# A change to a kernel

A Trainium2 kernel in Tile. Each change is traced through the code before it is run; then its result is given, and at the end why.

## The inputs

From the reference program:

~~~python
D_MODEL = 1024
BATCH = 1
SEQ = 256
DEPTH = 2
GRID_W = 64
CTX_LEN = 256
N_GROUPS = 4
GROUP_W = D_MODEL // 4
MIX_W = 4 * GROUP_W
SUB_W = GROUP_W // N_GROUPS
CHUNK = 128
POOL_WINDOWS = (2, 4, 8, 16)
MLA_HEADS = 4
QK_NOPE = 64
QK_ROPE = 32
V_HEAD = 64
QK_HEAD = QK_NOPE + QK_ROPE
Q_LORA = 3 * D_MODEL // 16
KV_LORA = D_MODEL // 8
ROPE_BASE = 10000.0
Q_BLOCK = 128
D_FF = 7 * D_MODEL // 2
N_EXPERTS = 8
TOP_K = 2
N_ADA = 6
EPS = 1e-6
N_DENSE = (DEPTH + 1) // 2
N_MOE = DEPTH // 2
OFF_A = 0
OFF_B = OFF_A + 2 * GROUP_W
OFF_CQ = OFF_B + GROUP_W
OFF_CKV = OFF_CQ + Q_LORA
OFF_CKR = OFF_CKV + KV_LORA
OFF_D = OFF_CKR + QK_ROPE
IN_W = OFF_D + GROUP_W
kernel_name = 'hybrid_parallel_groups_dit_block'
_drawn_inputs = setup_inputs
def setup_inputs(seed: int = 0) -> dict:
    key = jax.random.key(seed)
    ks = iter(jax.random.split(key, 40))
    def nrm(shape, scale):
        return jax.random.normal(next(ks), shape, jnp.float32) * scale
    def gain(shape, noise=0.02):
        return 1.0 + nrm(shape, noise)
    D = D_MODEL
    return {
        'x': nrm((BATCH, SEQ, D), 1.0),
        'c': nrm((BATCH, D), 1.0),
        'ctx': nrm((BATCH, CTX_LEN, D), 1.0),
        'c_ctx': nrm((D,), 1.0),
        'ada_w': nrm((DEPTH, D, N_ADA * D), 0.5 * D ** -0.5),
        'ada_b': nrm((DEPTH, N_ADA * D), 0.02),
        'norm1_g': gain((DEPTH, D)),
        'w_in': nrm((DEPTH, D, IN_W), D ** -0.5),
        'gmlp_norm_g': gain((DEPTH, GROUP_W)),
        'spatial_w': nrm((DEPTH, N_GROUPS, CHUNK, CHUNK), CHUNK ** -0.5),
        'spatial_b': gain((DEPTH, N_GROUPS, CHUNK)),
        'pool_w': nrm((DEPTH, N_GROUPS, SUB_W, SUB_W), SUB_W ** -0.5),
        'pool_scale': gain((DEPTH, GROUP_W), 0.1),
        'q_norm_g': gain((DEPTH, Q_LORA)),
        'w_uq': nrm((DEPTH, Q_LORA, MLA_HEADS * QK_HEAD), Q_LORA ** -0.5),
        'kv_norm_g': gain((DEPTH, KV_LORA)),
        'w_ukv': nrm((DEPTH, KV_LORA, MLA_HEADS * (QK_NOPE + V_HEAD)), KV_LORA ** -0.5),
        'qk_q_g': gain((DEPTH, QK_HEAD)),
        'qk_k_g': gain((DEPTH, QK_HEAD)),
        'fourier_w': nrm((DEPTH, GROUP_W, GROUP_W), GROUP_W ** -0.5),
        'w_out': nrm((DEPTH, MIX_W, D), MIX_W ** -0.5),
        'norm2_g': gain((DEPTH, D)),
        'ffn_w_gate': nrm((N_DENSE, D, D_FF), D ** -0.5),
        'ffn_w_up': nrm((N_DENSE, D, D_FF), D ** -0.5),
        'ffn_w_down': nrm((N_DENSE, D_FF, D), D_FF ** -0.5),
        'router_w': nrm((N_MOE, D, N_EXPERTS), D ** -0.5),
        'moe_w_gate': nrm((N_MOE, N_EXPERTS, D, D_FF), D ** -0.5),
        'moe_w_up': nrm((N_MOE, N_EXPERTS, D, D_FF), D ** -0.5),
        'moe_w_down': nrm((N_MOE, N_EXPERTS, D_FF, D), D_FF ** -0.5),
    }
def setup_inputs(seed=0):
    import zlib
    import numpy as np
    out = dict(_drawn_inputs(seed))
    spreads = {}
    factors = {'ctx': 5.045,
     'norm1_g': 4.306,
     'gmlp_norm_g': 8.0,
     'spatial_b': 8.0,
     'pool_scale': 2.672,
     'q_norm_g': 8.0,
     'kv_norm_g': 8.0,
     'qk_q_g': 8.0,
     'qk_k_g': 8.0,
     'norm2_g': 3.465}
    for name, (base, spread) in spreads.items():
        noise = np.random.default_rng([zlib.crc32(name.encode()), seed]).standard_normal(out[name].shape)
        drawn = base * np.exp(spread * noise) if base else spread * noise
        out[name] = jnp.asarray(drawn.astype(out[name].dtype))
    for name, factor in factors.items():
        out[name] = (out[name] * factor).astype(out[name].dtype)
    return out
~~~

## The kernel

This version passes the check below. Parts that the changes do not touch are left out, as marked.

~~~python
from contextlib import ExitStack
import numpy as np
import concourse.bass as bass
import concourse.bacc as bacc
import concourse.tile as tile
from concourse import mybir
from concourse.bass_utils import run_bass_kernel_spmd
F32 = mybir.dt.float32
F32R = mybir.dt.float32r
I32 = mybir.dt.int32
AF = mybir.ActivationFunctionType
ALU = mybir.AluOpType
AX = mybir.AxisListType
PSUM = bass.MemoryType.PSUM
D = 1024
T = 256
KT = 8
FF = 3584
NCH = 14
# ... lines 20 to 24 left out
for _n, _w in (("ident", 128), ("ones", 1), ("sel", 8), ("neghalf", 8), ("tri", 128), ("iota", 128), ("iota64", 128),
# ... lines 26 to 31 left out
for _n, _w in (("n1g", 8), ("n2g", 8), ("adab", 48), ("gmlp", 2), ("pscale", 2), ("qg", 2), ("kvg", 1)):
# ... lines 33 to 42 left out
def _consts():
# ... lines 44 to 46 left out
    put("ident", np.eye(128))
# ... lines 48 to 54 left out
    put("cs256", np.concatenate([np.cos(ang[:, 0::2]), np.sin(ang[:, 0::2]), np.cos(ang[:, 1::2]),
# ... lines 56 to 65 left out
    cosf = np.stack([cos, cos], axis=2).reshape(2, 128, 32)
    sinf = np.stack([-sin, sin], axis=2).reshape(2, 128, 32)
    put("cos", cosf.transpose(1, 0, 2).reshape(128, 64))
    put("sin", sinf.transpose(1, 0, 2).reshape(128, 64))
# ... lines 70 to 75 left out
    put("invc", ic.transpose(1, 0, 2).reshape(128, 512))
    e = np.arange(8)
    put("lt8", (e[None, :] < e[:, None]).astype(np.float32).reshape(1, 64))
    put("neghalf", -0.5)
    return c
def _pt(v):
    return v.reshape(-1, 128).T
def _layout(i):
    a = {}
    a["cst"] = _consts()
    a["cT"] = np.stack([_pt(i["c"][0]), _pt(i["c_ctx"])], axis=2).reshape(128, 16)
    tok = np.concatenate([i["x"][0], i["ctx"][0]], axis=0)
    a["xT"] = tok.reshape(2, 256, 8, 128).transpose(0, 3, 2, 1).reshape(2, 128, 2048)
    for l in range(2):
# ... lines 90 to 97 left out
        ps("adab", _pt(i["ada_b"][l]))
# ... lines 99 to 104 left out
        kv = i["w_ukv"][l].reshape(128, 4, 2, 64).transpose(0, 2, 1, 3).reshape(128, 512)
# ... lines 106 to 110 left out
        pb("ws", i["spatial_w"][l].transpose(2, 0, 1).reshape(128, 512))
        bs = np.repeat(i["spatial_b"][l].reshape(2, 2, 1, 128), 64, axis=2).reshape(2, 128, 128)
        pb("bs", bs.transpose(1, 0, 2).reshape(128, 256))
# ... lines 114 to 117 left out
        pb("wp", wp.reshape(128, 256))
        pb("wf", i["fourier_w"][l].reshape(2, 128, 256).transpose(1, 0, 2).reshape(128, 512))
        if l == 1:
            pb("rw", i["router_w"][0].reshape(8, 128, 8).transpose(1, 0, 2).reshape(128, 64))
# ... lines 122 to 126 left out
        cat = np.concatenate(cols, axis=1)
        wi = np.empty((5, 128, 2048), np.float32)
        cat = cat.reshape(8, 128, 5, 256)
        for u in range(5):
            c5 = cat[:, :, u]
            if u < 3:
                wi[u] = c5.reshape(8, 128, 2, 128).transpose(1, 2, 0, 3).reshape(128, 2048)
            else:
                wi[u] = c5.transpose(1, 0, 2).reshape(128, 2048)
        a[f"win{l}"] = wi
        a[f"wcq{l}"] = w[:, 768:896].reshape(8, 128, 128).transpose(1, 0, 2).reshape(128, 1024)
        w = i["w_out"][l]
        if l == 0:
            w = w.reshape(8, 128, 4, 2, 128).transpose(2, 1, 3, 0, 4)
# ... lines 141 to 147 stand in the diff
        o = np.empty((n, NCH, 3, 128, 2048), np.float32)
        if fm:
            for q, w in enumerate((g, u)):
                w = w.reshape(n, 8, 128, NCH, 2, 128).transpose(0, 3, 2, 4, 1, 5)
                o[:, :, q] = w.reshape(n, NCH, 128, 2048)
        else:
            w = np.stack([g, u]).reshape(2, n, 2, 4, 128, NCH, 256).transpose(1, 5, 2, 4, 3, 0, 6)
            o[:, :, :2] = w.reshape(n, NCH, 2, 128, 2048)
        o[:, :, 2] = d.reshape(n, NCH, 2, 128, 1024).transpose(0, 1, 3, 2, 4).reshape(n, NCH, 128, 2048)
        return o.reshape(n * NCH * 3, 128, 2048)
# ... lines 158 to 160 left out
def build(tc, I, out):
    nc = tc.nc
    V, S, G, PE = nc.vector, nc.scalar, nc.gpsimd, nc.tensor
# ... lines 164 to 169 left out
    sm, sm_close = pool("sm", bufs=4, side="left")
    wps = []
    turns = {"raw": 0, "split": 0, "unit": 0}
    def weights(name, nraw, nw):
        wps.append((*pool(name, bufs=2, side="left"), nraw, nw))
# ... lines 175 to 184 left out
    def raw_unit(src, n=2048):
        turns["unit"] += 1
        i = turns["unit"] % (len(more) + sum(w[2] for w in wps))
        if i < len(more):
            r = more[i]()
            if isinstance(r, list):
                for k, h in enumerate(r):
                    nc.sync.dma_start(h, src[:, k * 1024:k * 1024 + 1024])
                return r
        else:
            wp, bufs = ring("raw")
            r = wp.tile([128, n], F32, tag="raw", bufs=bufs, name="raw")
        newest[:] = [nc.sync.dma_start(r, src).ins]
        return r
    def split(r):
        wp, bufs = ring("split")
        hi = wp.tile([128, 1024], F32R, tag="wh", bufs=bufs, name="wh")
        S.activation(hi, r, AF.Copy)
        lo = wp.tile([128, 1024], F32R, tag="wl", bufs=bufs, name="wl")
        V.tensor_tensor(out=lo, in0=r, in1=hi.bitcast(F32), op=ALU.subtract)
        return hi, lo
    def halves(src, n=2048):
        r = raw_unit(src, n)
        return [split(h) for h in (r if isinstance(r, list) else [r[:, a:a + 1024] for a in range(0, n, 1024)])]
    def mm3(o, wh, wl, rh, rl, start, stop, **kw):
        PE.matmul(o, wh, rh, start=start, stop=False, **kw)
        PE.matmul(o, wh, rl, start=False, stop=False, **kw)
        PE.matmul(o, wl, rh, start=False, stop=stop, **kw)
    def hilo(hi, lo, src):
        S.activation(hi, src, AF.Copy)
        V.tensor_tensor(out=lo, in0=src, in1=hi.bitcast(F32), op=ALU.subtract)
# ... lines 216 to 224 left out
    nc.sync.dma_start(cT, I["cT"])
    nc.sync.dma_start(cst[:, :early], I["cst"][:, :early])
    nc.sync.dma_start(prs[0], I["prs0"])
    def load_prb(l):
        prb[l] = per.tile([128, NPRB], F32, tag="prb", name=f"prb{l}")
        nc.sync.dma_start(prb[l], I[f"prb{l}"])
    def ps_(l, n, a=0, w=1):
        return prs[l][:, PRS[n][0] + a:PRS[n][0] + a + w]
    def pb_(l, n):
        return prb[l][:, PRB[n][0]:PRB[n][1]]
    ident = C("ident")
    ones = C("ones")
    ada = [per.tile([128, 48, 2], F32, name=f"ada{l}") for l in range(2)]
    c32 = per.tile([128, 8, 32], F32, name="c32")
    V.memset(c32, 0.0)
    S.activation(c32[:, :, 0:2], cT, AF.Silu)
    def adav(l, j, kt, s):
        return ada[l][:, j * 8 + kt, s:s + 1]
# ... lines 243 to 245 left out
    def temps(name, **bufs):
        nonlocal tp_close, tq_close
        if tp_close is not None:
            tp_close()
            tq_close()
        tq, tq_close = pool(name + "q", bufs=1, side="right")
        tm, tp_close = pool(name, bufs=1, side="right")
        NB.update(bufs)
        tp.update({k: tq if k in ("t1", "t2") else tm for k in bufs})
    def t8(name, dt=F32R, shape=(128, 8, 256)):
        return a8.tile(list(shape), dt, tag="a8", name=name)
    def tt(tag, name, shape, dt=F32):
        return tp[tag].tile(list(shape), dt, tag=tag, bufs=NB[tag], name=name)
    def t4(name, shape=(128, 4, 256)):
        return tt("t4", name, shape)
    def t3(name):
        return tt("t3", name, (128, 2, 4, 96))
    def t2(name, shape=(128, 2, 256), dt=F32):
        return tt("t2", name, shape, dt)
    def t1(name, shape=(128, 256)):
        return tt("t1", name, shape)
    def ta(name, shape=(128, 256)):
        return tt("ta", name, shape)
# ... lines 269 to 302 stand in the diff
        r = sm.tile([128, 8], F32, tag="rs", bufs=12, name="rs")
        G.tensor_tensor(out=r[:, :n], in0=ms[:, :n], in1=C("neghalf", 0, n), op=ALU.pow)
        return r
    def stats(*ss):
        n = len(ss)
        ps = PS()
        for kt in range(8):
            j = kt % 4
            for i, s in enumerate(ss):
                sq = t1("sq")
                S.activation(sq, xs[s][:, kt], AF.Square)
                PE.matmul(ps[32 * j:32 * j + 32, i * 256:i * 256 + 256], ones.to_broadcast([128, 32]), sq, start=kt < 4 and i == 0,
                          stop=kt >= 4 and i == n - 1, tile_position=(0, 32 * j), skip_group_check=True)
        sb = t2("ssb", (128, 512))
        S.activation(sb[:, :n * 256], ps[:, :n * 256], AF.Copy)
        pt = PS()
        for t in range(2 * n):
            PE.matmul(pt[:, t:t + 1], sb[:, t * 128:t * 128 + 128], C("sel", 0, 1), start=True, stop=True)
        r = rstd(pt[:, :2 * n], 2 * n, D)
        R = []
        for i in range(n):
            pr = PS()
            for t in range(2):
                PE.transpose(pr[:, t * 128:t * 128 + 128], r[:, 2 * i + t:2 * i + t + 1].to_broadcast([128, 128]), ident)
            R.append(tt("R", "R", (128, 256)))
            S.activation(R[i], pr[:, :256], AF.Copy)
        return R if n > 1 else R[0]
    def modulate(l, n, jsh, jsc, s, R, kts, hi, lo=None):
        a, w = kts[0], len(kts)
        g = sm.tile([128, 8], F32, tag="gs", bufs=6, name="gs")
        V.scalar_tensor_tensor(g[:, :w], ada[l][:, jsc * 8 + a:jsc * 8 + a + w, s], 1.0, ps_(l, n, a, w), op0=ALU.add,
                               op1=ALU.mult)
        for i, kt in enumerate(kts):
            t_ = t1("nm")
            V.scalar_tensor_tensor(t_, xs[s][:, kt], g[:, i:i + 1], R, op0=ALU.mult, op1=ALU.mult)
            sh = adav(l, jsh, kt, s)
            S.activation(hi[:, kt], t_, AF.Identity, bias=sh)
            if lo is not None:
                V.scalar_tensor_tensor(lo[:, kt], t_, sh, hi[:, kt].bitcast(F32), op0=ALU.add, op1=ALU.subtract)
    ALL = list(range(8))
    def fm(w, xhl, n=256, kts=range(8), ps=None):
        ps = PW() if ps is None else ps
        last = len(xhl) - 1
# ... lines 346 to 351 left out
    def tm(ws, xhl):
        pss = [PW() for _ in xhl]
# ... lines 354 to 365 left out
    def kv_in(l, st, ps_ckv, ps_g1, c0):
        st.ckvg = ta("ckvg")
        S.activation(st.ckvg, ps_ckv[:, c0:c0 + 256], AF.Copy, scale=ps_(l, "kvg"))
        sq = ta("ckvs")
        S.activation(sq, ps_ckv[:, c0:c0 + 256], AF.Square)
        st.g1 = ta("g1")
        V.tensor_copy(st.g1[64:96], ps_g1[64:96, c0:c0 + 256])
        ss = PS()
# ... lines 374 to 376 left out
        kp = PS()
        st.k = t3("k")
        for t in range(2):
            PE.transpose(kp[:, 32 * t:32 * t + 32], st.g1[64:96, t * 128:t * 128 + 128], ident[64:96, 64:96])
        for t in range(2):
            V.tensor_copy(st.k[:, t, :, 64:96], kp[:, None, 32 * t:32 * t + 32].to_broadcast([128, 4, 32]))
    def q_in1(l, st, ps_g1, c0):
        st.cq1s = ta("cq1s", (64, 256))
        S.activation(st.cq1s, ps_g1[:64, c0:c0 + 256], AF.Square)
        st.cq1g = ta("cq1g", (64, 256))
        V.tensor_scalar(st.cq1g, ps_g1[:64, c0:c0 + 256], ps_(l, "qg", 1)[:64], None, op0=ALU.mult)
    def q_in0(l, st, ps_cq, c0):
        sq = ta("cq0s")
        S.activation(sq, ps_cq[:, c0:c0 + 256], AF.Square)
        st.cq0g = ta("cq0g")
        S.activation(st.cq0g, ps_cq[:, c0:c0 + 256], AF.Copy, scale=ps_(l, "qg", 0))
        ss = PS()
# ... lines 394 to 397 left out
    def headnorm(z, g, rope):
        zf = z.rearrange("p t h d -> p (t h) d")
        sq = t3("hsq").rearrange("p t h d -> p (t h) d")
        S.activation(sq, zf, AF.Square)
        ss = sm.tile([128, 8], F32, tag="hss", name="hss")
        V.tensor_reduce(out=ss, in_=sq, axis=AX.X, op=ALU.add)
        r = rstd(ss, 8, 96)
        V.tensor_tensor(out=zf, in0=zf, in1=r[:, :, None].to_broadcast([128, 8, 96]), op=ALU.mult)
        V.tensor_tensor(out=zf, in0=zf, in1=g[:, None, :].to_broadcast([128, 8, 96]), op=ALU.mult)
        if rope:
            for t in range(2):
# ... lines 409 to 413 left out
                w = ta("rp", (128, 4, 32))
                w4 = w.rearrange("p h (a b f) -> p h a b f", a=2, b=2)
                for b in range(2):
                    V.tensor_tensor(out=w4[:, :, :, b, :], in0=z4[:, :, :, 1 - b, :],
                                    in1=s4[:, None, :, b, :].to_broadcast([128, 4, 2, 8]), op=ALU.mult)
                V.tensor_tensor(out=zr, in0=zr, in1=co[:, None, :].to_broadcast([128, 4, 32]), op=ALU.mult)
                V.tensor_tensor(out=zr, in0=zr, in1=w, op=ALU.add)
    def head_t(z, name, scale=1.0):
        dst = t4(name, (96, 4, 256))
        for h2 in range(2):
            ps = PS()
            pv = ps.rearrange("p (h t) -> p h t", h=2)
            for h in range(2):
                for t in range(2):
                    PE.transpose(pv[:96, h, t * 128:t * 128 + 128], z[:, t, 2 * h2 + h, :], ident)
            S.activation(dst[:, 2 * h2:2 * h2 + 2, :], pv[:96], AF.Copy, scale=scale)
        return dst
    def kv_up(l, st, rope):
        r, k = st.kr, st.k
        st.v = tt("v", "v", (128, 2, 256))
        for t in range(2):
            ps = PS()
            PE.matmul(ps, st.ckvg[:, t * 128:t * 128 + 128], pb_(l, "wukv"), start=True, stop=True)
            S.activation(k[:, t, :, :64], ps[:, :256].rearrange("p (h d) -> p h d", h=4), AF.Copy,
# ... lines 438 to 441 left out
    def q_up(l, st, rope):
        r = st.qr
        q = t3("q")
        for t in range(2):
            ps = PS()
            PE.matmul(ps[:, :384], st.cq0g[:, t * 128:t * 128 + 128], pb_(l, "wuq0"), start=True, stop=False)
            PE.matmul(ps[:, :384], st.cq1g[:, t * 128:t * 128 + 128], pb_(l, "wuq1")[:64], start=False, stop=True)
            S.activation(q[:, t].rearrange("p h d -> p (h d)"), ps[:, :384], AF.Copy, scale=r[:, t:t + 1])
        headnorm(q, pb_(l, "gq"), rope)
        st.qT = head_t(q, "qT", SCALE)
    def attend(st, keys):
        nk = 2 * len(keys)
        pts = {}
        def soft(h, t):
            sc = PSC()
            for i, ks in enumerate(keys):
                PE.matmul(sc[:, i * 256:i * 256 + 256], st.qT[:, h, t * 128:t * 128 + 128], ks.kT[:, h, :],
                          start=True, stop=True)
            m = sm.tile([128, 6], F32, tag="mx", bufs=6, name="mx")
            V.tensor_reduce(out=m[:, 0:1], in_=sc[:, :nk * 128], axis=AX.X, op=ALU.max, negate=True)
            p = tb("p")
            S.activation(p[:, :nk * 128], sc[:, :nk * 128], AF.Exp, bias=m[:, 0:1], accum_out=m[:, 1:2])
            V.reciprocal(m[:, 2:3], m[:, 1:2])
            V.tensor_scalar(p[:, :nk * 128], p[:, :nk * 128], m[:, 2:3], None, op0=ALU.mult)
            tr = PTR()
            for k in range(nk):
                PE.transpose(tr[:, k * 128:k * 128 + 128], p[:, k * 128:k * 128 + 128], ident)
            pts[h] = tb("pt", (128, 4, 128))
            S.activation(pts[h][:, :nk], tr.rearrange("p (k q) -> p k q", k=4)[:, :nk], AF.Copy)
        def soft2(pr, t):
            sc = PSC()
            for j in range(2):
                PE.matmul(sc[:, j * 256:j * 256 + 256], st.qT[:, 2 * pr + j, t * 128:t * 128 + 128],
                          keys[0].kT[:, 2 * pr + j, :], start=True, stop=True)
            m = sm.tile([128, 6], F32, tag="mx", bufs=6, name="mx")
            V.tensor_reduce(out=m[:, 0:2], in_=sc.rearrange("p (j k) -> p j k", j=2), axis=AX.X, op=ALU.max,
                            negate=True)
            p = tb("p")
            for j in range(2):
                a = slice(j * 256, j * 256 + 256)
                S.activation(p[:, a], sc[:, a], AF.Exp, bias=m[:, j:j + 1], accum_out=m[:, 2 + j:3 + j])
            V.reciprocal(m[:, 4:6], m[:, 2:4])
            p2 = p.rearrange("p (j k) -> p j k", j=2)
            V.tensor_tensor(out=p2, in0=p2, in1=m[:, 4:6, None].to_broadcast([128, 2, 256]), op=ALU.mult)
            tr = PTR()
            for k in range(4):
                PE.transpose(tr[:, k * 128:k * 128 + 128], p[:, k * 128:k * 128 + 128], ident)
            pt = tb("pt", (128, 4, 128))
            S.activation(pt.rearrange("p k q -> p (k q)"), tr, AF.Copy)
# ... lines 491 to 503 left out
        for pr in range(2):
            for t in range(2):
                if nk == 2:
                    steps.append(lambda pr=pr, t=t: (soft2(pr, t), mix(pr, t)))
                    continue
                steps.append(lambda pr=pr, t=t: soft(2 * pr, t))
                steps.append(lambda pr=pr, t=t: (soft(2 * pr + 1, t), mix(pr, t)))
# ... lines 511 to 527 left out
    def gate_mix(l, st):
        ss = sm.tile([128, 2], F32, tag="vss", name="vss")
        for t in range(2):
            S.activation(t1("vsq"), st.va[:, t], AF.Square, accum_out=ss[:, t:t + 1])
# ... lines 532 to 536 left out
        for b in range(2):
            ps = PS()
# ... lines 539 to 543 left out
            y = t1("ya", (128, 2, 128))
            V.scalar_tensor_tensor(y, ps[:, :256].rearrange("p (t c) -> p t c", t=2), ps_(l, "gmlp", b),
                                   bs[:, b, None, :].to_broadcast([128, 2, 128]), op0=ALU.mult, op1=ALU.add)
# ... lines 547 to 549 left out
    def pool_mix(l, st):
        z = st.z
        inv = C("invc").rearrange("p (b t) -> p b t", b=2)
        s2 = t2("s2", (128, 2, 272))
        s4 = t2("s4", (128, 2, 272))
        s8 = s2[:, 1]
        V.tensor_tensor(out=s2[:, :, 1:272], in0=z[:, :, 0:271], in1=z[:, :, 1:272], op=ALU.add)
        V.tensor_tensor(out=s4[:, :, 2:271], in0=s2[:, :, 1:270], in1=s2[:, :, 3:272], op=ALU.add)
        d = t2("df")
        V.tensor_tensor(out=d[:64, 0], in0=s2[:64, 0, 8:264], in1=inv[:64, 0], op=ALU.mult)
        V.tensor_tensor(out=d[64:, 0], in0=s4[64:, 0, 8:264], in1=inv[64:, 0], op=ALU.mult)
        V.tensor_tensor(out=s8[:, 4:269], in0=s4[:, 1, 2:267], in1=s4[:, 1, 6:271], op=ALU.add)
        V.tensor_tensor(out=d[64:, 1], in0=s8[64:, 4:260], in1=s8[64:, 12:268], op=ALU.add)
        V.tensor_tensor(out=d[64:, 1], in0=d[64:, 1], in1=inv[64:, 1], op=ALU.mult)
        V.tensor_tensor(out=d[:64, 1], in0=s8[:64, 8:264], in1=inv[:64, 1], op=ALU.mult)
        V.tensor_tensor(out=d, in0=d, in1=z[:, :, 8:264], op=ALU.subtract)
        wpl = pb_(l, "wp").rearrange("p (b d) -> p b d", b=2)
        for b in range(2):
            ps = PS()
            PE.matmul(ps[:, :256], wpl[:, b, :], d[:, b], start=True, stop=True)
            sc = ps_(l, "pscale", b)
            S.activation(st.mh[:, 2 + b], ps[:, :256], AF.Copy, scale=sc)
            V.scalar_tensor_tensor(st.ml[:, 2 + b], ps[:, :256], sc, st.mh[:, 2 + b].bitcast(F32), op0=ALU.mult,
                                   op1=ALU.subtract)
    def fourier_in(st, pz):
        zd = st.zd = t2("zd")
        z0 = t1("z0")
        S.activation(z0, pz[:, :256], AF.Copy)
        V.tensor_tensor(out=zd[:, 0], in0=z0, in1=pz[:, 256:], op=ALU.add)
        V.tensor_tensor(out=zd[:, 1], in0=z0, in1=pz[:, 256:], op=ALU.subtract)
    def fourier_mix(l, st):
        cs = C("cs256").rearrange("p (t f) -> p t f", t=2)
        y = t2("fy")
        for b in range(2):
            ps = PS()
            for t in range(2):
                PE.matmul(ps[:, t * 256:t * 256 + 256], st.zd[:, t, b * 128:b * 128 + 128], cs[:, t, :], start=True, stop=True)
            a = t2("fa", (128, 2, 128, 2))
            S.activation(a, ps.rearrange("p (r c j) -> p c j r", r=2, c=2), AF.Copy)
            p2 = PS()
# ... lines 590 to 593 left out
        for b in range(2):
            ps = PS()
# ... lines 596 to 598 left out
    def wout(l, s, st):
        def step(u):
            for m, w in enumerate(halves(I[f"wout{l}"][u])):
                d = 2 * u + m
                ps = PW()
# ... lines 604 to 607 left out
                V.scalar_tensor_tensor(x, ps[:, :256], adav(l, 2, d, s), x, op0=ALU.mult, op1=ALU.add)
        return [lambda u=u: step(u) for u in range(4)]
    KORD = [6, 7, 0, 1, 2, 3, 4, 5]
    def u_out(st, b, ps, c0):
        if b == 0:
            st.u = t2("u")
        S.activation(st.u[:, b], ps[:, c0:c0 + 256], AF.Gelu_apprx_tanh)
    def v_out(st, ps):
        st.va = t2("va")
        S.activation(st.va.rearrange("p t f -> p (t f)"), ps, AF.Gelu_apprx_tanh)
    def z_out(st, b, ps, c0):
        if b == 0:
            st.z = t2("z", (128, 2, 272))
            V.memset(st.z[:, :, 0:8], 0.0)
            V.memset(st.z[:, :, 264:272], 0.0)
        V.tensor_copy(st.z[:, b, 8:264], ps[:, c0:c0 + 256])
# ... lines 624 to 630 stand in the diff
    pq, pq_close = pool("pq0", bufs=1, space=PSUM)
    PB = lambda: pb.tile([128, 512], F32, tag="b", name="b")
    turn = [0]
    def PS():
        turn[0] += 1
        return PB() if turn[0] % 5 > 2 else pq.tile([128, 512], F32, tag="b0", bufs=3, name="b0")
    PSC = PTR = lambda: PS()
    PW = lambda: pq.tile([128, 512], F32, tag="w", bufs=3, name="w")
    x_, c_ = St(), St()
    for s in (0, 1):
        nc.sync.dma_start(xs[s], I["xT"][s])
    big = lambda: [t8("adaw", F32, (128, 2048))]
    adaw[0] = ada0_load(0, big())
    adaw[4] = ada0_load(4, big())
    rw0 = t8("rw0", F32, (128, 2048))
    nc.sync.dma_start(rw0, I["win0"][0])
    adaw[1] = ada0_load(1, [t4("adaw", (128, 1024)) for _ in range(2)])
    for u in (5, 2, 6):
        adaw[u] = ada0_load(u)
    adaw[3] = ada0_load(3, [t2("adaw", (128, 512)) for _ in range(4)])
    adaw[7] = ada0_load(7, [tt(k, "adaw", (128, 512)) for k in ("v", "v", "tb", "tb")])
    R = stats(0, 1)
    ada0_unit(0)
    ada0_unit(4)
    xhl = [(t8("xh0"), t8("xl0")), (t8("xh1"), t8("xl1"))]
    for a in range(4):
        if a:
            with tc.high_priority():
                ada0_unit(a)
                ada0_unit(4 + a)
        for s in (1, 0):
            modulate(0, "n1g", 0, 1, s, R[s], [2 * a, 2 * a + 1], *xhl[s])
        if a == 0:
            ws = [split(rw0[:, 0:1024]), split(rw0[:, 1024:2048])]
            pckv, pg1 = PW(), PW()
        fm(ws[0], xhl, kts=[2 * a, 2 * a + 1], ps=pckv)
        fm(ws[1], xhl, kts=[2 * a, 2 * a + 1], ps=pg1)
    nc.sync.dma_start(cst[:, early:], I["cst"][:, early:])
    load_prb(0)
    def w0_u():
        for b, w in enumerate(halves(I["win0"][1])):
# ... lines 672 to 674 left out
    def w0_v():
        pv = tm(halves(I["win0"][3]), xhl)
        v_out(x_, pv[0])
        v_out(c_, pv[1])
    def w0_z():
        pz = [fm(w, xhl) for w in halves(I["win0"][2])]
# ... lines 681 to 683 left out
    def w0_d():
        pd = tm(halves(I["win0"][4]), xhl)
        fourier_in(x_, pd[0])
        fourier_in(c_, pd[1])
    kv_in(0, c_, pckv, pg1, 256)
    kv_in(0, x_, pckv, pg1, 0)
    kv_up(0, c_, False)
    for st, c0 in ((x_, 0), (c_, 256)):
        q_in1(0, st, pg1, c0)
    pcq = fm(halves(I["wcq0"], 1024)[0], xhl)
    kv_up(0, x_, True)
# ... lines 695 to 703 stand in the diff
    new_mix(c_)
    w_ = wout(0, 0, x_)
    merge([lambda: fourier_mix(0, c_), w_[0], lambda: gate_mix(0, c_)] + w_[1:] + [lambda: pool_mix(0, c_)],
          attend(c_, [c_]))
    fhl = (t8("fh"), t8("fl"))
    modulate(0, "n2g", 3, 4, 0, stats(0), ALL, *fhl)
    for f in wout(0, 1, c_):
# ... lines 711 to 717 stand in the diff
        nc.sync.dma_start(r, src)
        return r
    nc.sync.dma_start(prs[1], I["prs1"])
# ... lines 721 to 745 stand in the diff
        def down(c, hh, hl):
            for m, wd in enumerate(halves(I["ffn"][3 * c + 2])):
                for d in range(8):
                    a = slice(d * 128, d * 128 + 128)
                    o = acc[d // 2][:, (d % 2) * 256:(d % 2) * 256 + 256]
                    last = c == NCH - 1 and m == 1
                    first = c == 0 and m == 0 and d % 2 == 0
                    mm3(o, wd[0][:, a], wd[1][:, a], hh[m], hl[m], first, last and d % 2 == 1,
                        skip_group_check=True)
        prev = None
        for c in range(NCH):
            for f in extra.get(c, []):
                f()
            rg = raw_unit(I["ffn"][3 * c])
            ru = raw_unit(I["ffn"][3 * c + 1])
            hh, hl = [], []
            for m in range(2):
# ... lines 763 to 771 left out
                hh.append(fp.tile([128, 256], F32R, tag="hh", bufs=3, name="hh"))
                hl.append(fp.tile([128, 256], F32R, tag="hl", bufs=3, name="hl"))
# ... lines 774 to 777 left out
        down(NCH - 1, *prev)
        for d in range(8):
            x = xs[s][:, d]
            V.scalar_tensor_tensor(x, acc[d // 2][:, (d % 2) * 256:(d % 2) * 256 + 256], adav(0, 5, d, s), x,
                                   op0=ALU.mult, op1=ALU.add)
    fc = []
    def norm2_c():
        fc.extend((t8("fh"), t8("fl")))
        modulate(0, "n2g", 3, 4, 1, stats(1), ALL, *fc)
    ex0 = {c: [] for c in range(NCH)}
# ... lines 788 to 794 stand in the diff
    load_prb(1)
    x1, c1 = St(), St()
    xhl = []
    def l1_norm():
        xhl.append((t8("xh"), t8("xl")))
        modulate(1, "n1g", 0, 1, 0, stats(0), ALL, *xhl[0])
    def l1_kv():
        new_mix(x1)
        ws = halves(I["win1"][0])
        pckv, pg1 = fm(ws[0], xhl), fm(ws[1], xhl)
# ... lines 805 to 807 left out
    def l1_q():
        pcq = fm(halves(I["wcq1"], 1024)[0], xhl)
        q_in0(1, x1, pcq, 0)
        q_up(1, x1, True)
    def l1_f():
        fourier_in(x1, tm(halves(I["win1"][4]), xhl)[0])
        fourier_mix(1, x1)
    def l1_u():
        for b, w in enumerate(halves(I["win1"][1])):
            u_out(x1, b, fm(w, xhl), 0)
    def l1_v():
        v_out(x1, tm(halves(I["win1"][3]), xhl)[0])
        gate_mix(1, x1)
    def l1_z():
        for b, w in enumerate(halves(I["win1"][2])):
# ... lines 823 to 825 left out
    for c, f in ((0, l1_norm), (3, l1_kv), (4, l1_q)):
        ex1[c].append(f)
    for u in range(8, 24):
        ex1[u - 10 if u > 11 else u - 8].append(lambda u=u: ada1_unit(u))
# ... lines 830 to 835 left out
    TB = lambda name, shape: te.tile(list(shape), F32, tag="tb", name=name)
# ... lines 837 to 840 left out
    def PS():
        turn[0] += 1
        return PSC() if turn[0] % 2 else PTR()
    chain = PS
# ... lines 845 to 849 left out
    PW = fill
    def filler(f):
        def run():
            nonlocal PS
            PS = fill
            f()
            PS = chain
        return run
    chl = [tuple(t8(n, F32R, (128, 8, 258)) for n in ("xh", "xl"))]
    ch, cl = chl[0]
    gc = sm.tile([128, 8], F32, tag="gc", bufs=1, name="gc")
    V.scalar_tensor_tensor(gc, ada[1][:, 8:16, 1], 1.0, ps_(1, "n1g", 0, 8), op0=ALU.add, op1=ALU.mult)
    hilo(ch[:, :, 256:258], cl[:, :, 256:258], ada[1][:, 0:8, 1:2].to_broadcast([128, 8, 2]))
    for kt in range(8):
        g = gc[:, kt:kt + 1]
        S.activation(ch[:, kt, :256], xs[1][:, kt], AF.Copy, scale=g)
# ... lines 866 to 869 left out
    ws = halves(I["win1"][0])
    PW = chain
    pg1, pckv = fm(ws[1], chl, 258), fm(ws[0], chl, 258)
    PW = fill
    cc = [t1("cc") for _ in range(2)]
    for b, (ps, a, z) in enumerate(((pckv, 0, 128), (pg1, 64, 96))):
        V.tensor_tensor(out=cc[b][a:z], in0=ps[a:z, :256], in1=Rc[a:z], op=ALU.mult)
        V.tensor_scalar(cc[b][a:z], cc[b][a:z], ps[a:z, 256:257], None, op0=ALU.add)
# ... lines 878 to 883 left out
    def wout1(u, m, kt):
        if not wacc:
            wacc.extend(pq.tile([128, 512], F32, tag=f"acc{i}", name=f"acc{i}") for i in range(4))
        if m == 0:
            wraw[u] = raw_unit(I["wout1"][u])
# ... lines 889 to 893 left out
    def masks(gm, slots, numbers="iota"):
# ... lines 895 to 898 left out
    g2 = sm.tile([128, 8], F32, tag="g2", bufs=1, name="g2")
    V.scalar_tensor_tensor(g2, ada[1][:, 32:40, 0], 1.0, ps_(1, "n2g", 0, 8), op0=ALU.add, op1=ALU.mult)
    rw = pb_(1, "rw").rearrange("p (k e) -> p k e", k=8)
    V.tensor_tensor(out=c32[:, :, 0:8], in0=rw, in1=g2[:, :, None].to_broadcast([128, 8, 8]), op=ALU.mult)
    ps = fill()
    for kt in range(8):
        PE.matmul(ps[:, 0:8], adav(1, 3, kt, 0).to_broadcast([128, 128]), rw[:, kt], start=kt == 0, stop=kt == 7)
    shl = sm.tile([128, 8], F32, tag="shl", bufs=1, name="shl")
    V.tensor_copy(shl, ps[:, 0:8])
    spares = [t8("spare", F32, (128, 2048)) for _ in range(NPRE)]
# ... lines 909 to 912 left out
    for i in range(NPRE + 1):
        first[i] = old() if i == 2 else spares[i - (i > 2)]
        nc.sync.dma_start(first[i], I["moe"][i])
# ... lines 916 to 919 left out
    PW = PS
# ... lines 921 to 924 left out
    hT = t8("hT", F32)
    NHT = 4
    ps = PS()
    for d in range(8):
        x = xs[0][:, d]
        xlast = V.scalar_tensor_tensor(x, wacc[d // 2][:, (d % 2) * 256:(d % 2) * 256 + 256], adav(1, 2, d, 0), x,
                                       op0=ALU.mult, op1=ALU.add).ins
        sq = t1("sq")
# ... lines 933 to 937 left out
        PE.matmul(o[:, :256], ones.to_broadcast([128, 32]), sq, start=d < 4, stop=False, tile_position=(0, 32 * j),
                  skip_group_check=True)
        PE.matmul(o[:, 256:], c32[:, d, :], x, start=False, stop=d >= 4, tile_position=(0, 32 * j),
                  skip_group_check=True)
    sb = t2("ssb", (128, 512))
    sbi = S.activation(sb, ps, AF.Copy).ins
    ps = PS()
    for t in range(2):
        PE.matmul(ps[:, t:t + 1], sb[:, t * 128:t * 128 + 128], C("sel", 0, 1), start=True, stop=True)
    R = rstd(ps[:, :2], 2, D)
    pt = PS()
    for t in range(2):
        PE.matmul(pt[:, t * 8:8 + t * 8], sb[:, 256 + t * 128:384 + t * 128], C("sel"), start=True, stop=True)
    with tc.issue_after(sbi):
        for d in range(NHT, 8):
            S.activation(hT[:, d], xs[0][:, d], AF.Copy, scale=g2[:, d:d + 1])
    rt = sm.tile([128, 2, 16], F32, bufs=1, name="rt")
    L = sm.tile([128, 2, 8], F32, tag="L", bufs=1, name="L")
    for t in range(2):
        V.scalar_tensor_tensor(L[:, t], pt[:, t * 8:8 + t * 8], R[:, t:t + 1], shl, op0=ALU.mult, op1=ALU.add)
    la = L[:, :, None, :].to_broadcast([128, 2, 8, 8])
    lb = L[:, :, :, None].to_broadcast([128, 2, 8, 8])
    gt = t1("gt", (128, 2, 8, 8))
    eq = t1("eq", (128, 2, 8, 8))
    V.tensor_tensor(out=gt, in0=la, in1=lb, op=ALU.is_gt)
    V.tensor_tensor(out=eq, in0=la, in1=lb, op=ALU.is_equal)
    lt8 = C("lt8").rearrange("p (e j) -> p e j", e=8)
    V.tensor_tensor(out=eq, in0=eq, in1=lt8[:, None].to_broadcast([128, 2, 8, 8]), op=ALU.mult)
    V.tensor_tensor(out=gt, in0=gt, in1=eq, op=ALU.add)
    gate, slot = rt[:, :, 0:8], rt[:, :, 8:16]
    sel = sm.tile([128, 2, 8], F32, tag="sel", bufs=1, name="sel")
    selr = sm.tile([128, 2, 8], F32, tag="selr", bufs=1, name="selr")
    V.tensor_reduce(out=sel, in_=gt, axis=AX.X, op=ALU.add)
    V.tensor_scalar(selr, sel, 1.5, None, op0=ALU.is_lt)
    pp = PS()
    PE.matmul(pp[:, 0:16], C("tri"), selr.rearrange("p t e -> p (t e)"), start=True, stop=False)
    PE.matmul(pp[:, 8:16], ones.to_broadcast([128, 128]), selr[:, 0], start=False, stop=True)
    V.tensor_scalar(slot, selr, -1e4, 1e4, op0=ALU.mult, op1=ALU.add)
    V.tensor_tensor(out=slot, in0=slot, in1=pp[:, :16].rearrange("p (t e) -> p t e", t=2), op=ALU.add)
    gm0 = t2("gm", (128, 2, 1, 128))
    last_mask = masks(gm0, [[slot[:, t, 0:1] for t in range(2)]])
    ht = t8("ht", F32, (128, 2, 1024))
    for t in range(2):
        for k4 in range(2):
            ps = fill()
            for k in range(4):
                PE.transpose(ps[:, k * 128:k * 128 + 128], hT[:, k4 * 4 + k, t * 128:t * 128 + 128], ident)
            a = slice(k4 * 512, k4 * 512 + 512)
            if k4:
                V.tensor_scalar(ht[:, t, a], ps, R[:, t:t + 1], None, op0=ALU.mult)
            else:
                S.activation(ht[:, t, a], ps, AF.Copy, scale=R[:, t:t + 1])
    NR = NE - 1
    cap = sm.tile([128, 8], F32, tag="cap", bufs=1, name="cap")
    slr = sm.tile([128, 4, NR], F32, tag="slr", bufs=1, name="slr")
    cnti = sm.tile([128, 2], I32, tag="cnti", bufs=1, name="cnti")
    ordi = sm.tile([128, NR], I32, tag="ordi", bufs=1, name="ordi")
    with tc.issue_after(last_mask):
        mxl = sm.tile([128, 2, 4], F32, tag="mxl", bufs=1, name="mxl")
        V.tensor_reduce(out=mxl[:, :, 0], in_=L, axis=AX.X, op=ALU.max)
        V.tensor_tensor(out=L, in0=L, in1=mxl[:, :, 0:1].to_broadcast([128, 2, 8]), op=ALU.subtract)
        S.activation(gate, L, AF.Exp)
        V.tensor_tensor(out=gate, in0=gate, in1=selr, op=ALU.mult)
        V.tensor_reduce(out=mxl[:, :, 1], in_=gate, axis=AX.X, op=ALU.add)
        V.reciprocal(mxl[:, :, 2], mxl[:, :, 1])
        V.tensor_tensor(out=gate, in0=gate, in1=mxl[:, :, 2:3].to_broadcast([128, 2, 8]), op=ALU.mult)
        cnt = sm.tile([128, 8], F32, tag="cnt", bufs=1, name="cnt")
        pp = PS()
        for t in range(2):
            PE.matmul(pp[:, 0:8], ones.to_broadcast([128, 128]), selr[:, t], start=t == 0, stop=t == 1)
        V.tensor_copy(cnt, pp[:, 0:8])
        r3 = [128, NR, NR]
        ca = cnt[:, None, 1:8].to_broadcast(r3)
        cb = cnt[:, 1:8, None].to_broadcast(r3)
        rg = t1("rg", tuple(r3))
        re_ = t1("rq", tuple(r3))
        V.tensor_tensor(out=rg, in0=ca, in1=cb, op=ALU.is_gt)
        V.tensor_tensor(out=re_, in0=ca, in1=cb, op=ALU.is_equal)
        V.tensor_tensor(out=re_, in0=re_, in1=lt8[:, 1:8, 1:8], op=ALU.mult)
        V.tensor_tensor(out=rg, in0=rg, in1=re_, op=ALU.add)
        rk = sm.tile([128, NR], F32, tag="rk", bufs=1, name="rk")
        V.tensor_reduce(out=rk, in_=rg, axis=AX.X, op=ALU.add)
        pm = t1("pm", tuple(r3))
        V.tensor_tensor(out=pm, in0=rk[:, None, :].to_broadcast(r3), in1=C("iota", 0, NR)[:, :, None].to_broadcast(r3),
                        op=ALU.is_equal)
        V.tensor_tensor(out=rg, in0=pm, in1=C("iota", 1, 8)[:, None, :].to_broadcast(r3), op=ALU.mult)
        V.tensor_reduce(out=rk, in_=rg, axis=AX.X, op=ALU.add)
        V.tensor_copy(ordi, rk)
        r4 = [128, 4, NR, NR]
        pg = t1("pg", tuple(r4))
        V.tensor_tensor(out=pg, in0=rt.rearrange("p t (a e) -> p (t a) e", a=2)[:, :, None, 1:8].to_broadcast(r4),
                        in1=pm[:, None].to_broadcast(r4), op=ALU.mult)
        V.tensor_reduce(out=slr, in_=pg, axis=AX.X, op=ALU.add)
        V.memset(cap[:, 0:1], 128.0)
        V.tensor_scalar(cap[:, 1:8], pm[:, 0], 64.0, 64.0, op0=ALU.mult, op1=ALU.add)
        V.tensor_tensor(out=cnt, in0=cnt, in1=cap, op=ALU.subtract)
        cmx = sm.tile([128, 2], F32, tag="cmx", bufs=1, name="cmx")
        V.tensor_reduce(out=cmx[:, 0:1], in_=cnt, axis=AX.X, op=ALU.max)
        V.tensor_scalar(cnti[:, 0:1], cmx[:, 0:1], 512.0, None, op0=ALU.add)
# ... lines 1037 to 1040 left out
    def PS():
        turn[0] += 1
        return pq.tile([128, 512], F32, tag="tr", bufs=2, name="b") if turn[0] % 2 else pq.tile([128, 512], F32, tag="b", name="b")
    def slots_of(st, gm, gates):
        st.gT = gp.tile([128, 256], F32R, tag="gT", name="gT")
        st.g = sm.tile([128, 1], F32, tag="sg", bufs=8, name="sg")
        ps = PS()
        for t in range(2):
            PE.transpose(ps[:, t * 128:t * 128 + 128], gm[t], ident)
        for t in range(2):
            PE.matmul(ps[:, 256:257], gm[t], gates[t], start=t == 0, stop=t == 1)
        S.activation(st.gT, ps[:, :256], AF.Copy)
# ... lines 1053 to 1057 left out
    def prep_full(slots, gates, gm=None):
        st = St()
        if gm is None:
            gm = t2("gm", (128, 2, 1, 128))
            masks(gm, [slots])
        gm = [gm[:, t, 0] for t in range(2)]
        e = t8("ef", F32R, (128, 2, 8, 128))
        for k4 in range(2):
            ps = PS()
            gather(gm, range(4 * k4, 4 * k4 + 4), ps, 128)
            for k in range(4):
                kt = 4 * k4 + k
                sh = adav(1, 3, kt, 0)
                S.activation(e[:, 0, kt], ps[:, k * 128:k * 128 + 128], AF.Identity, bias=sh)
                V.scalar_tensor_tensor(e[:, 1, kt], ps[:, k * 128:k * 128 + 128], sh, e[:, 0, kt].bitcast(F32), op0=ALU.add,
# ... lines 1073 to 1076 left out
    def prep_small(ranks):
        n = len(ranks)
        gm = t8("gms", F32, (128, 2, n, 128))
        masks(gm, [[slr[:, 2 * t + 1, r:r + 1] for t in range(2)] for r in ranks], "iota64")
        es = t8("es", F32, (128, 8, n, 64))
        for kt in range(8):
            ps = PS()
# ... lines 1084 to 1088 left out
        for i, r in enumerate(ranks):
# ... lines 1090 to 1092 left out
            sts.append(st)
# ... lines 1094 to 1096 left out
    def unit_at(e, u):
        if isinstance(e, int):
            return I["moe"][e * NCH * 3 + u]
        return I["moe"][bass.ds(e * (NCH * 3) + u, 1)].rearrange("a p f -> p (a f)")
    def split_unit(e, u):
        if isinstance(e, int) and e == 0 and u in first:
            r = first[u]
            ws = []
            for a in (0, 1024):
                nsplit[0] += 1
                with ExitStack() as st:
# ... lines 1108 to 1110 left out
                    ws.append(split(r[:, a:a + 1024]))
            return ws
        return halves(unit_at(e, u))
    def full(st, e):
        yd = []
        def down(c, g):
# ... lines 1117 to 1119 left out
            for m in range(2):
                PE.transpose(pt[:, m * 128:m * 128 + 128], g[:, m * 128:m * 128 + 128], ident)
            hhl = t2("hhl", (128, 2, 256), F32R)
# ... lines 1123 to 1130 left out
        def chunk(c):
# ... lines 1132 to 1139 left out
            g = t1("sg")
# ... lines 1141 to 1144 left out
            prev.append(g)
            if c == NCH - 1:
                down(c, prev.pop())
                st.y = t8("y", F32R, (128, 2, 1024))
                for q in range(2):
                    a = slice(q * 512, q * 512 + 512)
                    S.activation(st.y[:, 0, a], yd[q], AF.Copy, scale=st.g)
# ... lines 1152 to 1155 left out
    def add_to(d, ps):
        x = xs[0][:, d]
        V.scalar_tensor_tensor(x, ps, adav(1, 5, d, 0), x, op0=ALU.mult, op1=ALU.add)
    def scatter_full(st):
        for d2 in range(4):
            ps = PS()
# ... lines 1162 to 1168 left out
    def small(st, e, last=False):
        yd = []
        def down(c, g):
            if not yd:
                yd.append(pq.tile([128, 512], F32, tag="ys", name="ys"))
            pt = pq.tile([128, 512], F32, tag="tr", bufs=2, name="tr")
            for m in range(2):
                PE.transpose(pt[:, m * 64:m * 64 + 64], g[64:, m * 128:m * 128 + 128], ident[64:, 64:])
            h = t1("hs", (128, 128))
            V.tensor_copy(h, pt[:, :128])
            r = raw_unit(unit_at(e, c * 3 + 2))
            rs = r if isinstance(r, list) else [r[:, 0:1024], r[:, 1024:2048]]
            for m in range(2):
                for q in range(2):
                    PE.matmul(yd[0][64 * q:64 * q + 64, :], h[:, m * 64:m * 64 + 64], rs[m][:, q * 512:q * 512 + 512],
                              start=c == 0 and m == 0, stop=c == NCH - 1 and m == 1, tile_position=(0, 64 * q))
        prev = []
        def chunk(c):
            ps = pq.tile([128, 512], F32, tag="gu", bufs=2, name="gu")
            for hf in range(2):
                r = raw_unit(unit_at(e, c * 3 + hf))
                rs = r if isinstance(r, list) else [r[:, 0:1024], r[:, 1024:2048]]
                for k in range(4):
                    kt = 4 * hf + k
                    for q in range(2):
                        a = (k % 2) * 512 + q * 256
                        PE.matmul(ps[64 * q:64 * q + 64, :256], st.e[:, kt], rs[k // 2][:, a:a + 256], start=kt == 0,
# ... lines 1196 to 1278 left out
def kernel(**inputs):
# ... lines 1280 to 1282 left out
    I = {}
    for k, a in arrays.items():
        I[k] = nc.dram_tensor(f"in_{k}", a.shape, F32, kind="ExternalInput").ap()
# ... lines 1286 to 1291 left out
~~~

## The check

Each version is built for the chip and then run in the instruction-level simulator with its race detector on. The run must end, and the outputs must be finite and agree with the reference within bounds. A version can fail by a data race, a semaphore race, a deadlock, NaN or inf, wrong values, a read of memory that it has not written, or a refusal by the build. The simulator fills memory that was never written with NaN and refuses most reads of bytes that still belong to an earlier tile. Tile gives a tile its slot at its first write; tiles of one tag take their slots in the order in which the code first writes them, while other ready work may be reordered; a deadlock over slots is found when the kernel is built.

## Change 1, to the kernel above

~~~diff
--- before.py
+++ after.py
@@ -141,7 +141,9 @@
         else:
             w = w.reshape(4, 2, 128, 1024)[[3, 0, 1, 2]].transpose(0, 2, 1, 3)
         a[f"wout{l}"] = w.reshape(4, 128, 2048)
-    a["ada0"] = i["ada_w"][0].reshape(8, 128, 24, 256).transpose(2, 1, 0, 3).reshape(24, 128, 2048)
+    a["ada0"] = np.concatenate(
+        [i["ada_w"][0][:, :2048].reshape(8, 128, 8, 256).transpose(2, 1, 0, 3).reshape(8, 128, 2048),
+         i["ada_w"][0][:, 2048:].T.reshape(16, 2, 128, 1024).transpose(0, 2, 1, 3).reshape(16, 128, 2048)])
     a["ada1"] = i["ada_w"][1].T.reshape(24, 2, 128, 1024).transpose(0, 2, 1, 3).reshape(24, 128, 2048)
     def units(g, u, d, fm):
         n = g.shape[0]
@@ -269,34 +271,38 @@
     def tb(name, shape=(128, 512)):
         return TB(name, shape)
     adaw = {}
-    aw = None
     def ada0_load(u, tiles=None):
         if tiles is None:
-            if u < 20:
-                tiles = [raw_unit(I["ada0"][u])] if u < 8 or u % 2 else [aw]
-            else:
-                tiles = [ada_raw(I["ada0"][u])]
-            load = u > 7 and u < 20 and u % 2 == 0
+            tiles = [raw_unit(I["ada0"][u])]
         else:
-            load = True
-        n = 2048 // len(tiles)
-        if load:
+            n = 2048 // len(tiles)
             for i, t in enumerate(tiles):
                 nc.sync.dma_start(t, I["ada0"][u][:, i * n:i * n + n])
+        n = 2048 // len(tiles)
         return [t[:, a:a + 256] for t in tiles for a in range(0, n, 256)]
     def ada0_unit(u):
-        r = adaw[u] if u in adaw else ada0_load(u)
-        ps = PS() if u < 8 else PW()
+        r = adaw[u]
+        ps = PS()
         for kt in range(8):
             j = kt % 4
             PE.matmul(ps[32 * j:32 * j + 32, :256], c32[:, kt, :], r[kt],
                       start=kt < 4, stop=kt >= 4, tile_position=(0, 32 * j))
-        sb = (ta if u < 8 else t1)("adasb")
+        sb = ta("adasb")
         S.activation(sb, ps[:, :256], AF.Copy)
         for m in range(2):
             PE.matmul(ps[:, 256 + 2 * m:258 + 2 * m], sb[:, m * 128:m * 128 + 128], C("sel", 0, 2), start=True, stop=True)
         V.tensor_tensor(out=ada[0][:, 2 * u:2 * u + 2, :], in0=ps[:, 256:260].rearrange("p (m i) -> p m i", m=2),
                         in1=ps_(0, "adab", 2 * u, 2)[:, :, None].to_broadcast([128, 2, 2]), op=ALU.add)
+    def ada_cols(l, u, src, n):
+        r = src.rearrange("p (m k) -> p m k", m=2)
+        e = V if l == 0 else V
+        for m in range(2):
+            for i in range(n):
+                j = r[:, m] if i == n - 1 else tt("jk", "junk", (128, 1024))
+                e.scalar_tensor_tensor(j, r[:, m], 1.0, cb[0][:, i], op0=ALU.mult, op1=ALU.mult,
+                                       accum_out=ada[l][:, 2 * u + m, i:i + 1])
+        a = ada[l][:, 2 * u:2 * u + 2, :n]
+        e.tensor_tensor(out=a, in0=a, in1=ps_(l, "adab", 2 * u, 2)[:, :, None].to_broadcast([128, 2, n]), op=ALU.add)
     def rstd(ss, n, dim):
         ms = sm.tile([128, 8], F32, tag="ms", name="ms")
         V.tensor_scalar(ms[:, :n], ss, 1.0 / dim, EPS, op0=ALU.mult, op1=ALU.add)
@@ -624,7 +630,7 @@
     def new_mix(st):
         st.mh, st.ml = t8("mh"), t8("ml")
     NPRE = 3
-    temps("tp0", t4=3, t3=3, t2=8, t1=4, ta=6, tb=3, v=2, R=2)
+    temps("tp0", jk=1, t4=3, t3=3, t2=8, t1=3, ta=5, tb=3, v=2, R=2)
     TB = lambda name, shape: tt("tb", name, shape)
     weights("w0", 3, 3)
     pb, pb_close = pool("pb", bufs=2, space=PSUM)
@@ -695,9 +701,19 @@
     q_in0(0, x_, pcq, 0)
     q_in0(0, c_, pcq, 256)
     q_up(0, x_, True)
-    aw = t8("aw", F32, (128, 2048))
+    cb = []
+    def cast_c():
+        cb[:] = [t8("cb", F32, (128, 2, 1024))]
+        for i in range(2):
+            for k4 in range(2):
+                ps = PS()
+                for k in range(4):
+                    PE.transpose(ps[:, k * 128:k * 128 + 128],
+                                 c32[:, k4 * 4 + k, i:i + 1].to_broadcast([128, 128]), ident)
+                S.activation(cb[0][:, i, k4 * 512:k4 * 512 + 512], ps, AF.Copy)
+    cast_c()
     new_mix(x_)
-    ada0s = lambda *us: lambda: [ada0_unit(u) for u in us]
+    ada0s = lambda *us: lambda: [ada_cols(0, u, raw_unit(I["ada0"][u]), 2) for u in us]
     merge(pri(1000, attend(x_, [x_, c_])),
           [ada0s(8, 9), w0_v, w0_u, ada0s(10, 11), lambda: gate_mix(0, x_), w0_z, w0_d, lambda: fourier_mix(0, x_),
            ada0s(12, 13), ada0s(16, 17, 18, 19), lambda: q_up(0, c_, False), ada0s(14, 15), lambda: pool_mix(0, x_)])
@@ -711,7 +727,7 @@
         f()
     PS = PB
     pq_close()
-    temps("tp1", t4=3, t3=2, t2=6, t1=3, ta=5, v=2, R=1)
+    temps("tp1", jk=1, t4=2, t3=2, t2=6, t1=3, ta=5, v=2, R=1)
     rx, rx_close = pool("rx", bufs=1, side="left")
     def ada_raw(src):
         r = rx.tile([128, 2048], F32, tag="rx", bufs=1, name="rx")
@@ -721,25 +737,8 @@
     pq, pq_close = pool("pq1", bufs=1, space=PSUM)
     PW = lambda: pq.tile([128, 512], F32, tag="gu", bufs=2, name="gu")
     fp, fp_close = pool("fp", bufs=2, side="right")
-    cb = t8("cb", F32, (128, 2, 1024))
-    def cast_c():
-        for i in range(2):
-            for k4 in range(2):
-                ps = PS()
-                for k in range(4):
-                    PE.transpose(ps[:, k * 128:k * 128 + 128],
-                                 c32[:, k4 * 4 + k, i:i + 1].to_broadcast([128, 128]), ident)
-                S.activation(cb[:, i, k4 * 512:k4 * 512 + 512], ps, AF.Copy)
     def ada1_unit(u):
-        r = (raw_unit if u > 14 else ada_raw)(I["ada1"][u]).rearrange("p (m k) -> p m k", m=2)
-        n = 2 if u < 8 else 1
-        for m in range(2):
-            for i in range(n):
-                j = r[:, m] if n == 1 else t4("junk", (128, 1024))
-                V.scalar_tensor_tensor(j, r[:, m], 1.0, cb[:, i], op0=ALU.mult, op1=ALU.mult,
-                                       accum_out=ada[1][:, 2 * u + m, i:i + 1])
-        a = ada[1][:, 2 * u:2 * u + 2, :n]
-        V.tensor_tensor(out=a, in0=a, in1=ps_(1, "adab", 2 * u, 2)[:, :, None].to_broadcast([128, 2, n]), op=ALU.add)
+        ada_cols(1, u, (raw_unit if u > 14 else ada_raw)(I["ada1"][u]), 2 if u < 8 else 1)
     def ffn(s, fhl, extra):
         fh, fl = fhl
         acc = [pq.tile([128, 512], F32, tag=f"acc{i}", name=f"acc{i}") for i in range(4)]
@@ -788,7 +787,7 @@
     ex0[1] += pri(100, [norm2_c])
     ex0[0].append(cast_c)
     for u in range(4):
-        ex0[3 + u].append(lambda u=u: ada0_unit(20 + u))
+        ex0[3 + u].append(lambda u=u: ada_cols(0, 20 + u, ada_raw(I["ada0"][20 + u]), 2))
     for u in range(8):
         ex0[3 + u].append(lambda u=u: ada1_unit(u))
     ffn(0, fhl, ex0)
~~~

### Trace

1. The hunks, in the diff's order.
   - `_layout`: units 8..23 of `ada0` become transposed rows, `[128 output rows, 1024 k]` twice. Units 0..7 keep the matmul layout.
   - `ada0_load`/`ada0_unit`: the `aw` path and `ada_raw` path go, leaving only preloaded units 0..7.
   - New `ada_cols`: VectorE product with `accum_out` into `ada[l]`, junk in new tag `jk`, 4 KiB per partition.
   - `tp0`: `jk=1` added, `t1` 4 to 3, `ta` 6 to 5.
   - `aw` in pool `a8` is replaced by a `cb` that `cast_c()` fills; `ada0s` uses `ada_cols`.
   - `tp1`: `jk=1` added, `t4` 3 to 2.
   - The old `cb`/`cast_c` is removed, `ada1_unit` calls `ada_cols`, and units 20..23 go through it with `ada_raw`.

2. Layout. `ada_w[0][:, 2048:].T` is `[4096, 1024]`; `reshape(16, 2, 128, 1024)` puts output column 2048 + 256v + 128m + p at unit v, block m, partition p. After the transpose and concatenation, unit u = 8 + v holds ada columns 2u + m. `ada_cols` writes `ada[l][:, 2 * u + m, i:i + 1]`. For u = 8 that is 16 and 17, for u = 23 it is 46 and 47, of 48. The free dim is k in natural order. `cast_c` puts `c32[:, kt, i]` at columns kt*128 + p of `cb`, also natural order. The sums match.

3. `ada_cols` with n = 2. At i = 0 the product goes to `jk` and reads `r[:, m]`; at i = 1 `j=r[:, m]`, so the operand is overwritten only on its last read. Output and input coincide exactly, element for element, so this is not a partial overlap. Is `r` possibly a list? `raw_unit` can return one, but in the passing code `ada0_load` sliced `t[:, a:a + 256]` on that same return for odd units in this same phase, which a list would refuse. Both operands are SBUF fp32 at partition 0, and the accumulator is fp32: legal.

4. Who writes `cb` before its first read? `cast_c()` runs in the code before `merge(...)`, so `cb[0]` exists when the first `ada0s(8, 9)` lambda runs. `ex0[0].append(cast_c)` replaces it with a second tile; units 20..23 and `ada1_unit` start at chunk 3 and read the second. `c32[:, :, 0:8]` is overwritten only in layer 1's router part.

5. Pool `a8`. `aw` was first written in the merge, before the last mixing; the first `cb` takes its place ahead of `new_mix(x_)`, with last read at unit 19 in that merge. The second `cb` is first written at chunk 0, after `fh`, `fl` and before `fc` at chunk 1, as the removed tile was. The sequence of `a8` tiles keeps its length.

6. Tag `ta` with 5 slots in `tp0`. After `kv_in` for both streams and `q_in1` for both, the live tiles are `x_.ckvg`, `x_.cq1s`, `x_.cq1g`, `c_.cq1s`, `c_.cq1g`: five. `kv_up(0, x_, True)` wants `rp`, but its matmuls read `ckvg` before `headnorm`, which frees that slot. In `q_in0(0, x_)`, `cq0s` makes five; `cq0g` waits for `cq0s`, whose remaining reader should be the `ss` sum. Those lines are left out, but nothing printed makes that sum need `cq0g`. Then `x_.cq0g`, `x_.cq1g`, `c_.cq1g`, `c_.cq0g` are four, and `q_up`'s matmuls read the first two before `headnorm` wants `rp`. Five slots suffice.

7. Tag `t1` with 3 slots: users such as `sq`, `nm`, `z0`, `vsq`, `ya` are written and consumed in the same step. `adasb` for units 8 and up no longer uses it. No circle appears.

8. Space. `tp0` gains 4096 bytes for `jk` and loses 1024 + 1024, net +2048 per partition; `tp1` gains 4096 and loses one `t4` slot of 4*256*4 = 4096, net 0. The total cannot be formed from the printed lines.

9. Tag `t4` in `tp1`, now 2 slots. Which tiles use it? The junk of `ada1_unit` used it and now uses `jk`; that is presumably why one slot was cut. But `head_t` also does `dst = t4(name, (96, 4, 256))`, one tile per call, for `st.qT` and, with `kT` read in the same shape by `ks.kT[:, h, :]`, for the keys (the call in `kv_up` is among left-out lines). In `tp0` the x attention with keys `[x_, c_]` holds `c_.kT`, `x_.kT`, `x_.qT`: three tiles, with `t4=3`.

10. Does layer 1 need three as well? `l1_q` writes `x1.qT` at chunk 4 of the second ffn, and `l1_kv` at chunk 3 comes before it, with `new_mix(x1)` and the ckv products of x1; so `x1.kT` and `x1.qT` hold two slots from there. After the ffn the context stream's `pg1, pckv = fm(ws[1], chl, 258), fm(ws[0], chl, 258)` feeds `cc`, the compressed key/value of `c1`, whose `kT` is the third. Could a fresh `temps` come between? The old pools hold the live `x1.qT`, and the block after it makes `TB` from a separate pool `te` because `tp1` has no `tb`. `tp1` also declares `v=2`, one for x1 and one for c1. The printed lines thus point to `tp1` staying open, though the `c1` key call itself is left out.

11. The slots by hand. Slot 0: `x1.kT`. Slot 1: `x1.qT`. Third tile `c1.kT`: its first write waits for slot 0 or 1. Their readers are in `soft`: `for i, ks in enumerate(keys): PE.matmul(... st.qT[:, h, ...], ks.kT[:, h, :] ...)`, for every head. `qT` multiplies `c1.kT` itself, so slot 1 cannot be released before `c1.kT` is written. `x1.kT` is read through head 3; each earlier head's softmax reduces over `sc[:, :nk * 128]`, including the `c1` half, and score tiles rotate over few PSUM banks, so those reads cannot all finish without `c1.kT`. The wait is a circle, and reordering ready work does not open it. In the passing code the junk tiles were all dead by then and three slots sufficed exactly.

12. Weighing. Values, `cb` lifetime, `ta` and `a8` close. The 2 KiB growth of `tp0` is a possible but unshown refusal. The `t4` cut in `tp1` counts only the junk and leaves two slots for three simultaneously live head tiles; that is independent of schedule. The forecast is a slot deadlock found while the kernel is built, with uncertainty from the left-out layer 1 key lines.

Verdict before the run: it deadlocks (chance of passing: 23 in 100).

### Result

The version deadlocked.

~~~text
DeadlockException: Deadlock detected!
Tile kT_8584 (needed by I-8590, InstActivation from kernel.py::435) is waiting for a slot of tag 't4' of pool 'tp1' (bufs=2); all of that tag's slots are held by kT_6001, qT_6287.
Tile s_8908 (needed by I-8909, InstMatmult from kernel.py::464) is waiting for a slot of tag 's' (without tag= or offset=, a tile's tag is its name) of pool 'pq2' (bufs=2); all of that tag's slots are held by s_8591, s_8858.
Tile wh_9477 (needed by I-9478, InstActivation from kernel.py::204) is waiting for a slot of tag 'wh' (without tag= or offset=, a tile's tag is its name) of pool 'w0' (bufs=3); all of that tag's slots are held by wh_9183, wh_9238, wh_9473.
If the tiles on a line above must be live at the same time, raise bufs= for their tag or give some of them another tag.
  line 1286, in kernel: with tile.TileContext(nc, schedule_with_timeline_sim=True) as tc:
~~~

## Trying a fix

Steps 9 to 11 found this fault: `kT_8584` waits for tag `t4` of `tp1`, whose `bufs=2` slots are held by `kT_6001` and `qT_6287`. The waits for `s_8908` and `wh_9477` are likely its consequences. A third slot is needed; lending `t4` to the junk pays for it.

~~~diff
--- before.py
+++ after.py
@@ -299,5 +299,5 @@
         for m in range(2):
             for i in range(n):
-                j = r[:, m] if i == n - 1 else tt("jk", "junk", (128, 1024))
+                j = r[:, m] if i == n - 1 else tt("t4" if l or u > 19 else "jk", "junk", (128, 1024))
                 e.scalar_tensor_tensor(j, r[:, m], 1.0, cb[0][:, i], op0=ALU.mult, op1=ALU.mult,
                                        accum_out=ada[l][:, 2 * u + m, i:i + 1])
@@ -728,5 +728,5 @@
     PS = PB
     pq_close()
-    temps("tp1", jk=1, t4=2, t3=2, t2=6, t1=3, ta=5, v=2, R=1)
+    temps("tp1", t4=3, t3=2, t2=6, t1=3, ta=5, v=2, R=1)
     rx, rx_close = pool("rx", bufs=1, side="left")
     def ada_raw(src):
~~~

Three `t4` slots hold `x1.kT`, `x1.qT` and the context `kT`. Junk is written only for units 20 to 23 of layer 0 and units 0 to 7 of layer 1, all in the first ffn, so it is dead before those tiles. `tp1` keeps the passing version's size. The risks left are `tp0`, which is 2048 bytes larger per partition, and a value or race fault that the deadlock hid. Passing is more likely than not. Chance of passing: 80 in 100.

The patched version passed the check.

The run confirms that three `t4` slots suffice and that no second fault was hidden, `tp0`'s growth included; the patched version was not run on a chip. The patch cures the fault for the check and gives up `tp1`'s separate junk slot. "Junk is written only for" holds for `t4`: `ada0s` also writes junk for units 8 to 19, in `jk`. That the third tile is the context's key rests partly on left-out calls.

## Why change 1 failed

Tiles of one tag share its `bufs` slots, and a slot is freed only after the last use of the tile in it. The scores in `soft` need the query and both keys before either holder can go, so no order of ready work opens the circle. Before the change, `tp1`'s own `t4=3` protected these lines.

On a chip. The build stops while the instructions are being ordered, so no program exists and nothing reaches a chip.

The trace in hindsight. The forecast was right. Steps 9 to 11 decided it by counting the live `t4` tiles.

Step 5 is false: "with last read at unit 19 in that merge". The list gives `ada0s(16, 17, 18, 19)` and later `ada0s(14, 15)`, so unit 15 is last in list order; the conclusion does not change.

Steps 6 and 10 rest partly on left-out lines: the `ss` sum in `q_in0` and the `c1` key call. The message shows for step 10 that `tp1` stays open and a further key is made. The patched version passed with `ta=5` in both pools and with the larger `tp0`, so the doubts of steps 6 and 8 did not come true.

To carry over. When a change cuts a tag's `bufs=` because one user moved to another tag, count the remaining users that must be live together, including those in later phases of the same pool. Here the key, query and second key of one attention needed all three slots.
